# A change to a kernel

A Trainium2 kernel in raw Bass. Each change is traced through the code before it is run; then its result is given, and at the end why.

## The inputs

From the reference program:

~~~python
D_MODEL = 1024
BATCH = 1
SEQ = 512
DEPTH = 1
CHUNK = 64
CONV_DIM = D_MODEL // 2
CONV_WIDTH = 31
N_HEADS = 8
HEAD_DIM = 64
ATT_DIM = N_HEADS * HEAD_DIM
QBLOCK = 128
D_FF = ((8 * D_MODEL + 3 * 256 - 1) // (3 * 256)) * 256
EPS = 1e-6
IN_COLS = 2 * CONV_DIM + 3 * ATT_DIM + 2 * D_MODEL
MOBA_HEADS = D_MODEL // 128
MOBA_WIDTH = MOBA_HEADS * HEAD_DIM
DIFF_HEADS = D_MODEL // 256
DIFF_QK_WIDTH = DIFF_HEADS * 2 * HEAD_DIM
DIFF_VDIM = 2 * HEAD_DIM
DIFF_WIDTH = DIFF_HEADS * DIFF_VDIM
MIX_WIDTH = MOBA_WIDTH + DIFF_WIDTH
IN_WIDTH = 4 * MOBA_WIDTH + 2 * DIFF_QK_WIDTH + 2 * DIFF_WIDTH
MOBA_BLOCK = 256
MOBA_TOPK = 3
MOBA_QCHUNK = 32
DIFF_QBLOCK = 128
NORM_EPS = 1e-6
NEG_INF = -1e30
_drawn_inputs = setup_inputs
def setup_inputs(seed=0):
    out = dict(first_inputs(seed))
    for name, value in second_inputs(seed + 1).items():
        if name != "x":
            out[name + "_2"] = value
    return out
def setup_inputs(seed=0):
    import zlib
    import numpy as np
    out = dict(_drawn_inputs(seed))
    spreads = {}
    factors = {'conv_ln_b': 4.366,
     'b_conv_branch': 2.746,
     'norm_g_2': 7.524,
     'moba_q_norm_2': 8.0,
     'moba_k_norm_2': 8.0,
     'diff_q_norm_2': 8.0,
     'diff_k_norm_2': 8.0,
     'lambda_q1_2': 8.0,
     'lambda_k1_2': 6.279,
     'lambda_q2_2': 5.84,
     'lambda_k2_2': 8.0,
     'diff_subln_2': 8.0}
    for name, (base, spread) in spreads.items():
        noise = np.random.default_rng([zlib.crc32(name.encode()), seed]).standard_normal(out[name].shape)
        drawn = base * np.exp(spread * noise) if base else spread * noise
        out[name] = __import__('jax').numpy.asarray(drawn.astype(out[name].dtype))
    for name, factor in factors.items():
        out[name] = (out[name] * factor).astype(out[name].dtype)
    return out
~~~

## The kernel

This version passes the check below. Parts that the changes do not touch are left out, as marked.

~~~python
from contextlib import ExitStack
import numpy as np
import concourse.bass as bass
from concourse import mybir
F32 = mybir.dt.float32
F32R = mybir.dt.float32r
BF16 = mybir.dt.bfloat16
ALU = mybir.AluOpType
ACT = mybir.ActivationFunctionType
AX = mybir.AxisListType
P = 128
T = 512
D = 1024
KC = D // P
TB = T // P
CONV = 512
CC = CONV // P
# ... lines 18 to 23 left out
UNIT = KC * P
U_GLU, U_V, U_QK, U_LO, U_STEP = 0, 8, 12, 20, 24
U_AT, U_WO, U_UP, U_DN = 40, 44, 52, 96
U_Q2, U_VG, U_W2, UNITS = 120, 136, 152, 160
# ... lines 28 to 41 left out
        self.eng, self.sem, self.base, self.k, self.i, self.per = eng, sem, 0, 0, None, 0
# ... lines 43 to 46 left out
    def wait(self, back=0):
        n = self.base + self.k - back
        self.eng.wait_ge(self.sem, n if self.i is None else self.i * self.per + n)
    def enter(self, i, per, first=0):
        self.i, self.per = i, per
        self.base += self.k - first * per
        self.first, self.k = first, 0
# ... lines 54 to 57 left out
def two_layer_block(nc, xT, vecs, wstream, outT):
    with ExitStack() as ctx:
        at = {}
# ... lines 61 to 68 left out
        def sem(name):
            return ctx.enter_context(nc.semaphore(name))
        ones = place("ones", [P, P], F32)
        ident = place("ident", [P, P], F32)
        head_sel = place("head_sel", [P, 158], F32R)
        ncol = place("ncol", [P, 4, 4], F32)
# ... lines 75 to 80 left out
        a_hi = place("a_hi", [P, KC, T], F32R)
        a_lo = place("a_lo", [P, KC, T], F32R)
# ... lines 83 to 85 left out
        w_hi = place("w_hi", [P, 2, UNIT], F32R)
        w_lo = place("w_lo", [P, 2, UNIT], F32R)
# ... lines 88 to 92 left out
        scale_row = place("scale_row", [P, T], F32)
# ... lines 94 to 98 left out
            def put(name, shape, dt):
                size = int(np.prod(shape[1:])) * (2 if dt == BF16 else 4)
                t = place(name, shape, dt, pos[0])
                pos[0] += -(-size // 128) * 128
                assert pos[0] <= limit, (name, pos[0] - limit)
                return t
# ... lines 105 to 108 left out
        put = arena_map()
# ... lines 110 to 125 left out
        put = arena_map(at["q_hi"])
# ... lines 127 to 133 left out
        put = arena_map()
# ... lines 135 to 137 left out
        put = arena_map()
        h_hi = put("h_hi", [P, FC, T], F32R)
        h_lo = put("h_lo", [P, FC, T], F32R)
        put = arena_map(at["h_lo"] + 14 * 4 * T)
        wx_hi = put("wx_hi", [P, 2, UNIT], F32R)
        wx_lo = put("wx_lo", [P, 2, UNIT], F32R)
        put = arena_map(at["b_hi"])
        wy_hi = put("wy_hi", [P, 2, UNIT], F32R)
        wy_lo = put("wy_lo", [P, 2, UNIT], F32R)
        put = arena_map(at["a_hi"])
# ... lines 148 to 151 left out
        put = arena_map(at["a_hi"])
        ffo = put("ffo", [P, KC, T], F32)
        sq_f = put("sq_f", [P, KC, T], F32)
        put = arena_map()
        sq_f2 = put("sq_f2", [P, KC, T], F32)
        r_exp3 = put("r_exp3", [P, TB, P], F32)
        put = arena_map()
        y_qk = put("y_qk", [P, 16, T], F32)
        def y_at(j):
            return at["y_qk"] + 4 * T * j
        d_sq = place("d_sq", [P, T], F32, y_at(4))
        d_y = place("d_y", [P, T], F32, y_at(0))
        bias_h = place("bias_h", [P, T], F32, at["vec"] + 4 * VEC["lambdas"])
        assert at["bias_h"] + 4 * T <= at["scale_row"]
        dist = put("dist", [P, T], F32)
        bias_2 = put("bias_2", [P, T], F32)
        q2_hi = put("q2_hi", [P, T], F32R)
        q2_lo = put("q2_lo", [P, T], F32R)
# ... lines 170 to 176 stand in the diff
        pt_hi = put("pt_hi", [P, 1280], F32R)
        pt_lo = put("pt_lo", [P, 1280], F32R)
        att2 = put("att2", [P, 2, T], F32)
        v2_hi = put("v2_hi", [P, TB, P + 64], F32R)
        v2_lo = put("v2_lo", [P, TB, P + 64], F32R)
        vd_hi = put("vd_hi", [P, TB, P], F32R)
        vd_lo = put("vd_lo", [P, TB, P], F32R)
        rows_y = place("rows_y", [32, T], F32, at["bias_2"])
        rows_t = place("rows_t", [32, T], F32, at["d_v"])
        rows_hi = place("rows_hi", [P, T], F32R, at["rx_d"])
        rows_lo = place("rows_lo", [P, T], F32R, at["rx_m"])
        sq_q = place("sq_q", [P, KC, T], F32, at["pt_hi"])
# ... lines 189 to 207 left out
        ps = ctx.enter_context(nc.psum_tensor("ps", [P, 8, 512], F32))
# ... lines 209 to 213 left out
        hi_ready, lo_ready, units_done = sem("hi_ready"), sem("lo_ready"), sem("units_done")
# ... lines 215 to 225 left out
        pah_ready, pal_ready, lo_clamped = sem("pah_ready"), sem("pal_ready"), sem("lo_clamped")
        av_ready, att_hi_done, att_drained = sem("av_ready"), sem("att_hi_done"), sem("att_drained")
        taps_done, mean_ready, conv_y, ln_var, ln_root = (
# ... lines 229 to 236 stand in the diff
        nb_ready, nb_used = sem("nb_ready"), sem("nb_used")
        lam_sum, lam_exp = sem("lam_sum"), sem("lam_exp")
# ... lines 239 to 241 left out
        qk2_hi, qk2_lo, v2_hi_ready, v2_lo_ready = sem("qk2_hi"), sem("qk2_lo"), sem("v2_hi_ready"), sem("v2_lo_ready")
# ... lines 243 to 272 left out
        S_COL = (896, 1024, 512, 0)
# ... lines 274 to 280 left out
        def is_diff(c):
            return c % 2 == 0
        def chunk_of(c):
            return (4 if is_diff(c) else 0) + c // 2
        def tq_of(c, head=0):
            return 3 * (c // 2) + (0 if is_diff(c) else 1 + head)
        W2_ORDER = tuple(chunk_of(c) for c in range(KC))
        NORM_ORDER = tuple(j for first in range(2) for c in range(first, KC, 2) for j in (chunk_of(c), KC + chunk_of(c)))
# ... lines 289 to 297 stand in the diff
        def v_bank(c):
            return 0 if c == 1 else 7
        GATE_RANK = (1, 0, 3, 2, 5, 4, 6, 7)
        def half_of(c, head):
            return head if is_diff(c) else 1 - head
        def kind_of(c):
            return 0 if is_diff(c) else 1
# ... lines 305 to 310 stand in the diff
        SECOND_BANKS = (0, 1, 6, 3)
        @block.sync
        def _(sp_eng):
# ... lines 314 to 339 left out
            for j in range(KC):
                sp_eng.wait_ge(out_ready, j + 1)
# ... lines 342 to 344 left out
        def _(pe):
            def products(out, s_hi, s_lo, m_hi, m_lo, first=False, last=False):
                pe.matmul(out, s_hi, m_hi, start=first, stop=False, skip_group_check=True)
                pe.matmul(out, s_hi, m_lo, start=False, stop=False, skip_group_check=True)
                return pe.matmul(out, s_lo, m_hi, start=False, stop=last, skip_group_check=True)
            def unit_tile(n, slot, bank, m_hi, m_lo, chunks=KC, at_chunk=0, first=True, last=True, fresh=None, late=None, middle=None):
                pe.wait_ge(lo_ready, n + 1)
                for c in range(chunks):
# ... lines 353 to 359 left out
                    mm = products(ps[:, bank, :], w_hi[:, slot, w], w_lo[:, slot, w],
                                  m_hi[:, at_chunk + c, :], m_lo[:, at_chunk + c, :],
                                  first=first and c == 0, last=last and c == chunks - 1)
                mm.then_inc(units_done, 1)
# ... lines 364 to 380 left out
            def first_four(u0, t0, m_hi, m_lo, x_hi, x_lo, fresh):
# ... lines 382 to 384 left out
                def piece(k, c):
                    mm = products(ps[:, FIRST_BANKS[k], :], *weights(k, c), m_hi[:, c, :], m_lo[:, c, :],
                                  first=c == 0, last=c == KC - 1)
# ... lines 388 to 404 left out
            def token_tiles(u0):
                for u in range(4):
                    pe.wait_ge(lo_ready, u0 + u + 1)
                    for kk in range(2):
                        c = 2 * u + kk
                        for b in range(TB):
                            tok = slice(b * P, (b + 1) * P)
# ... lines 412 to 416 left out
            for c in range(KC):
# ... lines 418 to 421 left out
                mm = products(ps[:, 0, :], w_hi[:, 0, w], w_lo[:, 0, w], a_hi[:, c, :], a_lo[:, c, :],
                              first=c == 0, last=c == KC - 1)
            mm.then_inc(units_done, 1)
            for c in range(KC):
# ... lines 426 to 430 left out
                mm = products(ps[:, 1, :], w_hi[:, 1, w], w_lo[:, 1, w], a_hi[:, c, :], a_lo[:, c, :],
                              first=c == 0, last=c == KC - 1)
# ... lines 433 to 493 left out
            def half_tile(n, side, bank, m_hi, m_lo, at_chunk, chunks=range(CC)):
                for c in chunks:
                    w = slice((side * CC + c) * P, (side * CC + c + 1) * P)
                    mm = products(ps[:, bank, :], w_hi[:, n % 2, w], w_lo[:, n % 2, w], m_hi[:, at_chunk + c, :], m_lo[:, at_chunk + c, :],
                                  first=c == 0, last=c == CC - 1)
# ... lines 499 to 612 left out
            def query_half(u, half):
# ... lines 614 to 619 left out
                for k in range(4 * half, 4 * half + 4):
                    w = slice(k * P, (k + 1) * P)
                    mm = products(ps[:, bank, :], w_hi[:, n % 2, w], w_lo[:, n % 2, w], a_hi[:, k, :], a_lo[:, k, :],
                                  first=k == 0, last=k == KC - 1)
                if half:
                    mm.then_inc(units_done, 1)
# ... lines 626 to 628 left out
            def square_sums(first, last):
                for u in range(first, last):
                    if u == KC:
                        pe.wait_ge(nb_used, KC)
                    pe.wait_ge(sq2_lo, u + 1)
# ... lines 634 to 638 left out
                    if u % KC == KC - 1:
                        mm.then_inc(ssq_ready, 1)
            def norm_rows(first, last):
                pe.wait_ge(sel_ready, 1)
                for n in range(first, last):
# ... lines 644 to 647 left out
                    out = ps[:, 1 + n % 3, :]
                    sel = sel_t[:, NORM_ORDER[n], :]
# ... lines 650 to 683 stand in the diff
                if part == 0:
                    pe.wait_ge(qk2_lo, 2 * c + 2)
                if c or part:
                    pe.wait_ge(s2_biased, 8 * c + (-1, 1, 4)[part])
                halves = [slice(64 * half_of(c, head), 64 * half_of(c, head) + 64) for head in range(2)]
                for n, b in enumerate(PART_BLOCKS[part]):
                    tok, keys = slice(b * P, (b + 1) * P), slice(0, (b + 1) * P)
                    for t, (q2, k2) in enumerate(((q2_hi, k2_hi), (q2_hi, k2_lo), (q2_lo, k2_hi))):
                        for head, rows in enumerate(halves):
                            mm = pe.matmul(scores_of(part, head, b), q2[rows, tok], k2[rows, keys], start=n == 0 and t == 0,
                                           stop=False, skip_group_check=True)
                            if t == 2 and n == len(PART_BLOCKS[part]) - 1:
                                mm.then_inc(s2_ready, 1)
            def transposes(c, head=0):
# ... lines 698 to 710 left out
                for j in range(TB):
                    for b in range(j, TB):
                        src = S_COL[b] + j * P
# ... lines 714 to 716 left out
            def values2(c, head=0):
# ... lines 718 to 725 left out
                if head == 0:
                    pe.wait_ge(v2_lo_ready, max(c + 1, 2))
# ... lines 728 to 733 left out
                for j in range(TB):
                    width = (TB - j) * P
                    w = slice(P_COL[j], P_COL[j] + width)
                    mm = products(ps[:, OUT_BANK, j * P:T], v_hi2[:, j, :], v_lo2[:, j, :],
                                  pt_hi[:, w], pt_lo[:, w], first=j == 0 and head == 0)
                mm.then_inc(av2_ready, 1)
            def den_rows(c):
                pe.wait_ge(rx_ready, c + 1)
                pe.wait_ge(ptl_ready, tq_of(c, 1) + 1)
                for b in range(TB):
                    mm = pe.transpose(ps[:, PT_BANK, b * P:(b + 1) * P], rx_m[:, b, :], ident[:, :])
                mm.then_inc(row2_ready, 1)
            def gate_half(c, half):
                gate_part(c, 4 * half, 4 * half + 4)
            def gate_part(c, first, last):
                if c >= KC:
# ... lines 750 to 759 stand in the diff
                    mm = products(ps[:, GATE_BANK, :], w_hi[:, n % 2, w], w_lo[:, n % 2, w], a_hi[:, k, :], a_lo[:, k, :],
                                  first=k == 0)
                if last == KC:
                    mm.then_inc(units_done, 1)
            def square_sum(c):
# ... lines 765 to 769 left out
                for b in range(TB):
                    mm = pe.matmul(ps[:, OUT_BANK, b * P:(b + 1) * P], rx_d[:, b, :], ident[:, :], start=False,
                                   stop=b == TB - 1, skip_group_check=True)
                mm.then_inc(dss_ready, 1)
            def out_chunks(t, first, last):
                high, low = out_weights(t)
                if first == 0:
                    pe.wait_ge(lo_ready, U_W2 + t + 1)
                for n in range(first, last):
# ... lines 779 to 781 left out
                    mm = products(ps[:, W2_BANKS[t], :], high[:, w], low[:, w], b_hi[:, j, :], b_lo[:, j, :],
                                  first=n == 0, last=n == KC - 1)
                if last == KC:
                    mm.then_inc(units_done, 1)
# ... lines 786 to 800 left out
            value_half(0, 0)
            square_sums(8, 14)
            value_half(0, 1)
            scores2(0, 0)
# ... lines 805 to 854 stand in the diff
            transposes(KC - 1, 1)
            values2(KC - 1, 0)
# ... lines 857 to 870 left out
        def _(act):
            A = Steps(act, act_step)
            def split_weights(n4, k, width=UNIT):
                act.wait_ge(raw_loaded[k], (n4 + 1) * 16)
                if not (isinstance(n4, int) and n4 * 4 + k < 2):
                    act.wait_ge(units_done, n4 * 4 + (k - 1))
                act.activation(w_hi[:, k % 2, 0:width], w_raw[:, k, 0:width], ACT.Copy).then_inc(hi_ready, 1)
            def ahead(n4, k, width=UNIT):
                split_weights(n4 if k < 2 else n4 + 1, (k + 2) % 4, width)
            def std(q):
                act.wait_ge(var_ready, q + 1)
                act.activation(ncol[:, 0, :], ps[:, 6, TB:2 * TB], ACT.Sqrt).then_inc(std_ready, 1)
            def split_first(u, k, hi):
                act.wait_ge(raw_loaded[k], (u // 4 + 1) * 16)
                act.activation(hi, w_raw[:, k, :], ACT.Copy).then_inc(hi_ready, 1)
            def split_next(u, k):
                act.wait_ge(raw_loaded[k], (u // 4 + 2) * 16)
                act.wait_ge(units_done, u + k + 1)
                act.activation(w_hi[:, k, :], w_raw[:, k, :], ACT.Copy).then_inc(hi_ready, 1)
            def row(q, dst):
                act.wait_ge(row_ready, q + 1)
                act.activation(dst[:, :], ps[:, 7, :], ACT.Copy).then_inc(row_copied, 1)
            act.preload_act_table(ACT.Sqrt)
            act.wait_ge(gain_loaded, 16)
            for c in range(KC):
                act.wait_ge(x_loaded[c], 16)
                act.activation(a_hi[:, c, :], resid[:, c, :], ACT.Copy, scale=col("g_mix_pre", c)).then_inc(split_hi, 1)
                if c == 0:
                    act.wait_ge(half_loaded, 16)
                    act.activation(w_hi[:, 0, 0:UNIT // 2], w_raw[:, 0, 0:UNIT // 2], ACT.Copy).then_inc(half_hi, 1)
                if c == 2:
                    act.wait_ge(raw_loaded[0], 16)
                    act.activation(w_hi[:, 0, UNIT // 2:], w_raw[:, 0, UNIT // 2:], ACT.Copy).then_inc(half_hi, 1)
            act.wait_ge(raw_loaded[1], 16)
            act.activation(w_hi[:, 1, 0:UNIT // 2], w_raw[:, 1, 0:UNIT // 2], ACT.Copy).then_inc(half_hi, 1)
            act.activation(w_hi[:, 1, UNIT // 2:], w_raw[:, 1, UNIT // 2:], ACT.Copy).then_inc(hi_ready, 1)
# ... lines 907 to 927 left out
            def split_unit(n):
                split_weights(n // 4, n % 4)
            def stage_qk(c):
                act.wait_ge(tile_drained, CREDIT + T_QK + 2 * c + 2)
                if c:
                    act.wait_ge(z_ready, 2 * c)
                act.activation(q_hi[:, :], q_raw[:, c, :], ACT.Copy, scale=0.125).then_inc(stage_hi, 1)
                act.activation(k_hi[:, :], k_raw[:, c, :], ACT.Copy).then_inc(stage_hi, 1)
# ... lines 936 to 1116 left out
            for j in range(KC):
                for r in range(DN_UNITS):
                    m = DN_UNITS * j + r
                    if r == 2:
                        act.wait_ge(units_done, U_DN + m + 1)
# ... lines 1122 to 1127 left out
                    if m >= 22:
                        act.wait_ge(units_done, U_DN + m + 1)
# ... lines 1130 to 1135 left out
            def square_q(u):
                act.wait_ge(tile_drained, CREDIT + T_Q2 + u + 1)
                if u >= KC:
                    act.wait_ge(ssq_ready, 1)
                y = y_qk[:, y_of(u), :]
                act.activation(sq_high(u), y, ACT.Square)
                act.activation(sq_q[:, u % KC, :], y, ACT.Square).then_inc(sq2_hi, 1)
            def split_out(t):
# ... lines 1144 to 1149 left out
                else:
                    act.wait_ge(units_done, U_W2 + t - 4)
                act.activation(out_weights(t)[0], w_raw[:, k, :], ACT.Copy).then_inc(hi_ready, 1)
            def row_root(n):
# ... lines 1154 to 1156 left out
                act.activation(rows_y[:, :], rows_t[:, :], ACT.Exp, scale=-0.5).then_inc(rows_std, 1)
            def row_high(n):
# ... lines 1159 to 1162 left out
                act.activation(rows_hi[0:32, :], ps[0:32, ROWS_V[n], :], ACT.Copy).then_inc(rows_hi_ready, 1)
            def stage_qk2(c):
                if c >= KC:
                    return
                act.wait_ge(nb_used, (0 if is_diff(c) else KC) + 2 * (c // 2) + 2)
                if c:
                    act.wait_ge(s2_ready, 6 * c)
                j = chunk_of(c)
                act.activation(q2_hi[:, :], y_qk[:, j, :], ACT.Copy).then_inc(qk2_hi, 1)
                act.activation(k2_hi[:, :], y_qk[:, KC + j, :], ACT.Copy).then_inc(qk2_hi, 1)
# ... lines 1173 to 1186 stand in the diff
                n = 8 * c + PART_SCORES[part]
                for head in range(2):
                    for b in PART_BLOCKS[part]:
                        n += 1
                        act.wait_ge(s2_biased, n)
                        w = slice(S_COL[b], S_COL[b] + (b + 1) * P)
                        e = act.activation(s2[:, head, w], s2[:, head, w], ACT.Exp, scale=-1.0,
# ... lines 1194 to 1196 left out
            def high_probs(c, head=0):
# ... lines 1198 to 1203 left out
                act.activation(pt_hi[:, :], psf[:, PT_BANK * 512:PT_BANK * 512 + 1280], ACT.Copy).then_inc(pth_ready, 1)
            def gate_sigmoid(c):
# ... lines 1206 to 1211 left out
                act.activation(e, e, ACT.Exp, scale=-1.0).then_inc(gate_sig, 1)
# ... lines 1213 to 1215 left out
            def first_root(c):
# ... lines 1217 to 1219 left out
                act.activation(d_y[:, :], d_y[:, :], ACT.Exp, scale=-0.5).then_inc(drs_ready, 1)
            def high_mixed(c):
# ... lines 1222 to 1225 left out
                act.activation(b_hi[:, chunk_of(c), :], att2[:, c % 2, :], ACT.Copy).then_inc(split_hi, 1)
# ... lines 1227 to 1251 left out
            split_unit(v_unit(0))
            square_q(14)
            split_unit(v_unit(1))
            square_q(15)
            exponentials(0, 0)
            split_unit(g_unit(0))
            row_root(1)
            stage_v2(0)
# ... lines 1260 to 1284 stand in the diff
                square_out(c)
# ... lines 1286 to 1292 stand in the diff
                exponentials(c + 2, 1)
                stage_qk2(c + 3)
            high_probs(KC - 3, 1)
            exponentials(KC - 2, 2)
            split_unit(g_unit(KC - 1))
# ... lines 1298 to 1320 left out
        def _(dve):
# ... lines 1322 to 1326 left out
            def tt(out, in0, in1, op):
                return dve.tensor_tensor(out, in0, in1, op)
            def low(out, in0, high):
                return dve.tensor_tensor(out, in0, high.bitcast(F32), ALU.subtract)
            def low_scaled(out, in0, scale, high):
                return dve.scalar_tensor_tensor(out=out, in0=in0, scalar=scale, in1=high.bitcast(F32),
                                                op0=ALU.mult, op1=ALU.subtract)
# ... lines 1334 to 1342 left out
            def norm(q, count, r_exp):
                var, t, r = (ps[:, 6, n * TB:(n + 1) * TB] for n in (1, 2, 3))
                y = ncol[:, 1, :]
# ... lines 1346 to 1348 left out
                V.do(dve.reciprocal(y, ncol[:, 0, :]))
                V.wait()
                V.do(tt(t, var, y, ALU.mult))
                V.wait()
                V.do(dve.scalar_tensor_tensor(out=t, in0=t, scalar=-0.5, in1=y, op0=ALU.mult, op1=ALU.mult))
                V.wait()
                V.do(dve.scalar_tensor_tensor(out=r, in0=t, scalar=1.5, in1=y, op0=ALU.add, op1=ALU.mult))
                V.wait()
                dve.tensor_copy(r_exp[:, :, :], r.rearrange("p (b o) -> p b o", o=1).to_broadcast([P, TB, P])
# ... lines 1358 to 1363 stand in the diff
                V.wait()
                add = V.do if c < last else (lambda x: x.then_inc(acc_ready, 1))
                add(tt(sq[:, 0, :], sq[:, 0, :], sq[:, c, :], ALU.add))
            def half_low(n):
                k, at_half = n // 2, n % 2
                w = slice(at_half * UNIT // 2, (at_half + 1) * UNIT // 2)
                dve.wait_ge(half_hi, n + 1)
                low(w_lo[:, k, w], w_raw[:, k, w], w_hi[:, k, w]).then_inc(half_lo, 1)
            for c in range(KC):
                dve.wait_ge(split_hi, c + 1)
                low_scaled(a_lo[:, c, :], resid[:, c, :], col("g_mix_pre", c), a_hi[:, c, :]).then_inc(split_lo, 1)
# ... lines 1375 to 1381 left out
            def drain(dst, t, u, bank):
                dve.wait_ge(units_done, u + 1)
                tt(dst, ps[:, bank, :], scale_row[:, :], ALU.mult).then_inc(tile_drained, 1)
            dve.wait_ge(consts, CONSTS)
            dve.wait_ge(vec_loaded, 16)
            def some_taps(first, last):
                for n in range(first, last):
                    c, k = n // TAPS, n % TAPS
                    src, w = u_pad[:, c, k:k + T], col("conv_w", n)
# ... lines 1391 to 1404 left out
            def glu_drain(n):
                dst = glu_b if n % 2 else glu_a
                drain(dst[:, n // 2 % 2, :], n, n, GLU_BANKS[n])
# ... lines 1408 to 1410 left out
            def qk_drain(n):
                dst = k_raw if n % 2 else q_raw
                drain(dst[:, n // 2, :], None, U_QK + n, QK_BANKS[n % 2])
            def gate_drain(g):
                dst = g_lo8[:, g, :] if g < KC else g_hi8[:, g - KC, :]
                drain(dst, None, gate_unit(g), LO_BANKS[g] if g < 4 else 0)
            def qk_low(c):
                dve.wait_ge(stage_hi, 2 * c + 1)
                low_scaled(q_lo[:, :], q_raw[:, c, :], 0.125, q_hi[:, :]).then_inc(stage_lo, 1)
                dve.wait_ge(stage_hi, 2 * c + 2)
                low(k_lo[:, :], k_raw[:, c, :], k_hi[:, :]).then_inc(stage_lo, 1)
            def v_low(c):
                dve.wait_ge(vstage_hi, c + 1)
                low(v_lo[:, :, :], v_tok[:, :, c * P:(c + 1) * P], v_hi[:, :, :]).then_inc(vstage_lo, 1)
# ... lines 1425 to 1617 left out
            def up_pairs(i, banks):
                for kk in range(2):
# ... lines 1620 to 1624 left out
                    tt(up_h[:, kk, :], up_u[:, kk, :], up_s[:, kk, :], ALU.mult).then_inc(x_new, 1)
                    dve.wait_ge(split_hi, i * 2 + (3 * KC + CC + kk + 1))
                    low(chunk(h_lo, j), up_h[:, kk, :], chunk(h_hi, j)).then_inc(split_lo, 1)
# ... lines 1628 to 1645 left out
            def row_variance(n):
                dve.wait_ge(ssq_ready, n + 1)
# ... lines 1648 to 1657 left out
            def row_low(n):
                dve.wait_ge(rows_hi_ready, n + 1)
                low(rows_lo[0:32, :], ps[0:32, ROWS_V[n], :], rows_hi[0:32, :]).then_inc(rows_split, 1)
            gains = [small[:, 5:6]] * 4 + [small[:, 6:7]] * 4 + [col("moba_k")] * 4 + [col("diff_k")] * 4
            def scaled_rows(first, last):
                for n in range(first, last):
                    j = NORM_ORDER[n]
# ... lines 1665 to 1687 stand in the diff
                if is_diff(c):
                    if c:
# ... lines 1690 to 1695 left out
            def biased(c, part):
                if c >= KC:
                    return
                for head in range(2):
                    bias = bias_2 if head and not is_diff(c) else bias_h
                    V.wait()
                    dve.wait_ge(s2_ready, 6 * c + 2 * part + head + 1)
                    if part == 0 and head and not is_diff(c):
                        dve.wait_ge(p2_joined, c // 2 + 1)
                    elif part == 0 and c:
                        dve.wait_ge(pt_ready, tq_of(c - 1, head) + 1)
                    V.do(dve.memset(small[:, 24:25], 0.0))
                    for b in PART_BLOCKS[part]:
                        w = slice(S_COL[b], S_COL[b] + (b + 1) * P)
                        dve.tensor_tensor_reduce(out=s2[:, head, w], in0=scores_of(part, head, b), in1=bias[:, (3 - b) * P:T],
                                                 scale=1.0, scalar=3.0e38, op0=ALU.add, op1=ALU.min,
                                                 accum_out=smax[:, head, b:b + 1]).then_inc(s2_biased, 1)
# ... lines 1713 to 1737 left out
            def den_spread(c):
# ... lines 1739 to 1745 left out
                else:
                    r = den[:, 1, :, :].rearrange("p h (b o) -> p b h o", o=1).to_broadcast([P, TB, 2, 64])
                    dve.tensor_copy(by_heads(rx_m[:, :, :]), r).then_inc(rx_ready, 1)
            def low_probs(c, head=0):
# ... lines 1750 to 1752 left out
                low(pt_lo[:, :], psf[:, PT_BANK * 512:PT_BANK * 512 + 1280], pt_hi[:, :]).then_inc(ptl_ready, 1)
            def gate2_drain(c):
                if c >= KC:
                    return
                dve.wait_ge(units_done, g_unit(c) + 1)
                tt(gate_g[:, chunk_of(c), :], ps[:, GATE_BANK, :], scale_row[:, :], ALU.mult).then_inc(g_drained, 1)
            def gated(c):
# ... lines 1760 to 1763 left out
                tt(att2[:, 1, :], ps[:, OUT_BANK, :], gate_e[:, chunk_of(c), :], ALU.mult).then_inc(out_read, 1)
            def gate_row(c):
# ... lines 1766 to 1768 left out
                tt(g, ps[:, PT_BANK, :], g, ALU.mult).then_inc(row2_used, 1)
# ... lines 1770 to 1799 left out
            scaled_rows(5, 8)
            dve.wait_ge(dist_ready, 2)
# ... lines 1802 to 1808 stand in the diff
            row_newton(1)
# ... lines 1810 to 1837 stand in the diff
                slopes(c + 2)
                value_low(c + 2)
                variance(c)
# ... lines 1841 to 1854 stand in the diff
                    gated(c + 1)
            gated(KC - 1)
            for t in range(KC):
                dve.wait_ge(units_done, U_W2 + t + 1)
                tt(out_sb[:, t, :], ps[:, W2_BANKS[t], :], resid[:, t, :], ALU.add).then_inc(out_ready, 1)
        @block.gpsimd
        def _(pool):
            def low_weights(n4, k, width=UNIT):
                pool.wait_ge(hi_ready, n4 * 4 + (k + 1))
                pool.tensor_tensor(w_lo[:, k % 2, 0:width], w_raw[:, k, 0:width], w_hi[:, k % 2, 0:width].bitcast(F32),
# ... lines 1865 to 1868 left out
            pool.memset(ident[:, :], 0.0).then_inc(consts, 1)
# ... lines 1870 to 1902 left out
            def low_unit(n):
                low_weights(n // 4, n % 4)
# ... lines 1905 to 1993 left out
            def stage_qk(c):
                if c >= KC:
                    return
                j = chunk_of(c)
                for n, (dst, src, hi) in enumerate(((q2_lo, j, q2_hi), (k2_lo, KC + j, k2_hi))):
                    pool.wait_ge(qk2_hi, 2 * c + n + 1)
                    hold()
                    low_of(dst[:, :], y_qk[:, src, :], hi[:, :]).then_inc(qk2_lo, 1)
            def gate_clamp(c):
                j = chunk_of(c)
                pool.wait_ge(g_drained, c + 1)
# ... lines 2005 to 2019 left out
            def low_out(t):
                n, k = U_W2 + t, t % 4
                hi, lo = out_weights(t)
                pool.wait_ge(hi_ready, n + 1)
                pool.tensor_tensor(lo, w_raw[:, k, :], hi.bitcast(F32), ALU.subtract).then_inc(lo_ready, 1)
# ... lines 2025 to 2041 left out
            low_unit(U_Q2 + 13)
            square_low(11)
            low_unit(U_Q2 + 14)
            square_low(12)
            low_unit(U_Q2 + 15)
            square_low(13)
            low_unit(v_unit(0))
            square_low(14)
            low_unit(v_unit(1))
            square_low(15)
            low_unit(g_unit(0))
# ... lines 2053 to 2078 stand in the diff
            gate_clamp(KC - 2)
            gate_clamp(KC - 1)
            gate_silu(KC - 2)
# ... lines 2082 to 2090 left out
def _stream(w_in, w_conv_branch, w_att_branch, w_out, w_up, w_down, w_in_2, w_out_2):
# ... lines 2092 to 2112 left out
        padded[:, :FC * P] = x
        dn += [padded[:, n * UNIT:(n + 1) * UNIT] for n in range(DN_UNITS)]
    t2 = tiles(w_in_2)
# ... lines 2116 to 2122 stand in the diff
    return np.ascontiguousarray(np.stack(units))
def kernel(**inputs):
    import concourse.bacc as _bacc
# ... lines 2126 to 2131 left out
    both = [np.concatenate([a[n][0], a[n][0]])[:, None] for n in ("moba_q_norm_2", "moba_k_norm_2", "diff_q_norm_2", "diff_k_norm_2")]
# ... lines 2133 to 2149 left out
~~~

## The check

Each version is built for the chip and then run in the instruction-level simulator with its race detector on. The run must end, and the outputs must be finite and agree with the reference within bounds. A version can fail by a data race, a semaphore race, a deadlock, NaN or inf, wrong values, a read of memory that it has not written, or a refusal by the build. The simulator fills memory that was never written with NaN and refuses most reads of bytes that still belong to an earlier tile.

## Change 1, to the kernel above

~~~diff
--- before.py
+++ after.py
@@ -170,7 +170,6 @@
         k2_hi = put("k2_hi", [P, T], F32R)
         k2_lo = put("k2_lo", [P, T], F32R)
         s2 = put("s2", [P, 2, 1280], F32)
-        v_t = put("v_t", [P, T], F32)
         d_v = put("d_v", [P, T], F32)
         rx_d = put("rx_d", [P, TB, P], F32)
         rx_m = put("rx_m", [P, TB, P], F32)
@@ -229,8 +228,8 @@
             sem("taps_done"), sem("mean_ready"), sem("conv_y"), sem("ln_var"), sem("ln_root"))
         conv_sum = sem("conv_sum")
         conv_clamped, conv_sig, conv_act = sem("conv_clamped"), sem("conv_sig"), sem("conv_act")
-        sq2_hi, sq2_lo, vt_ready, vt_done, g_drained, out_ready = (
-            sem("sq2_hi"), sem("sq2_lo"), sem("vt_ready"), sem("vt_done"), sem("g_drained"), sem("out_ready"))
+        sq2_hi, sq2_lo, token_scale, g_drained, out_ready = (
+            sem("sq2_hi"), sem("sq2_lo"), sem("token_scale"), sem("g_drained"), sem("out_ready"))
         x_new, sel_ready, dist_ready = sem("x_new"), sem("sel_ready"), sem("dist_ready")
         ssq_ready, rows_var, rows_std, rows_ready = sem("ssq_ready"), sem("rows_var"), sem("rows_std"), sem("rows_ready")
         rows_zeroed, rows_hi_ready, rows_split = sem("rows_zeroed"), sem("rows_hi_ready"), sem("rows_split")
@@ -289,9 +288,9 @@
         def y_of(u):
             return (4 + u, 8 + u, u - 8, u - 4)[u // 4]
         def v_unit(c):
-            return U_VG + (c if c < 2 else 2 * c - 1)
+            return U_VG + (c if c < 2 else 2 * c)
         def g_unit(c):
-            return U_VG + (2 if c == 0 else 15 if c == KC - 1 else 2 * c + 2)
+            return U_VG + (2 if c == 0 else 2 * c + 1)
         def sq_high(u):
             return sq_hi[u % KC // 4][:, u % 4, :]
         ROWS_U, ROWS_V = (4, 1), (5, 2)
@@ -305,6 +304,11 @@
         def scores_of(part, head, b):
             at = 384 if b == 0 else 0
             return ps[:, PART_BANKS[part][head], at:at + (b + 1) * P]
+        def value_block(c, b, vd, v2):
+            src = ps[:, v_bank(c), b * P:(b + 1) * P]
+            if is_diff(c):
+                return vd[:, b, :], src
+            return v2[:, b, :].rearrange("p (h f) -> p h f", f=64)[:, 0:3:2, :], src.rearrange("p (h f) -> p h f", f=64)
         def by_heads(buf):
             return buf.rearrange("p b (h f) -> p b h f", f=64)
         FIRST_BANKS = (4, 5, 2, 3)
@@ -650,34 +654,25 @@
                     pe.matmul(out, sel, rows_hi[:, :], start=True, stop=False)
                     pe.matmul(out, sel, rows_lo[:, :], start=False, stop=True).then_inc(nb_ready, 1)
             def value_half(c, half):
+                value_part(c, 4 * half, 4 * half + 4)
+            def value_part(c, first, last):
                 if c >= KC:
                     return
                 n = v_unit(c)
-                if half == 0:
+                if first == 0:
                     if c < 2:
                         pe.wait_ge(tile_drained, CREDIT + T_Q2 + 15 + c)
-                    elif c == 2:
-                        pe.wait_ge(g_drained, 1)
                     else:
-                        pe.wait_ge(v2_lo_ready, c)
+                        pe.wait_ge(g_drained, c)
                     pe.wait_ge(lo_ready, n + 1)
-                for k in range(4 * half, 4 * half + 4):
+                for k in range(first, last):
                     w = slice(k * P, (k + 1) * P)
-                    mm = products(ps[:, v_bank(c), :], w_hi[:, n % 2, w], w_lo[:, n % 2, w], a_hi[:, k, :], a_lo[:, k, :],
-                                  first=k == 0, last=k == KC - 1)
-                if half:
+                    for b in range(TB):
+                        tok = slice(b * P, (b + 1) * P)
+                        mm = products(ps[:, v_bank(c), tok], a_hi[:, k, tok], a_lo[:, k, tok], w_hi[:, n % 2, w], w_lo[:, n % 2, w],
+                                      first=k == 0 and b == 0, last=k == KC - 1 and b == TB - 1)
+                if last == KC:
                     mm.then_inc(units_done, 1)
-            def value_transposes(c):
-                if c >= KC:
-                    return
-                pe.wait_ge(vt_ready, c + 1)
-                if c == 0:
-                    pe.wait_ge(ssq_ready, 2)
-                if c >= 2:
-                    pe.wait_ge(g_drained, c)
-                for b in range(TB):
-                    mm = pe.transpose(ps[:, v_bank(c), b * P:(b + 1) * P], v_t[:, b * P:(b + 1) * P], ident[:, :])
-                mm.then_inc(vt_done, 1)
             def scores2(c, part):
                 if c >= KC:
                     return
@@ -750,10 +745,10 @@
                     return
                 n = g_unit(c)
                 if first == 0:
-                    if c in (0, KC - 1):
+                    if c == 1:
+                        pe.wait_ge(g_drained, 1)
+                    else:
                         pe.wait_ge(v2_lo_ready, c + 1)
-                    else:
-                        pe.wait_ge(vt_ready, c + 2)
                     pe.wait_ge(lo_ready, n + 1)
                 for k in range(first, last):
                     w = slice(k * P, (k + 1) * P)
@@ -805,50 +800,47 @@
             square_sums(14, 16)
             scores2(0, 1)
             value_half(1, 0)
-            value_transposes(0)
             scores2(0, 2)
             value_half(1, 1)
             gate_half(0, 0)
-            value_transposes(1)
             norm_rows(8, 11)
             gate_half(0, 1)
             norm_rows(11, 14)
-            value_half(2, 0)
+            gate_half(1, 0)
             norm_rows(14, 16)
-            value_half(2, 1)
+            gate_half(1, 1)
             for c in range(0, KC, 2):
                 transposes(c)
-                if c:
-                    value_transposes(c + 1)
                 scores2(c + 1, 0)
                 if 0 < c < KC - 2:
+                    gate_half(c + 1, 0)
+                    gate_half(c + 1, 1)
+                    scores2(c + 1, 1)
                     value_half(c + 2, 0)
+                    scores2(c + 1, 2)
                     value_half(c + 2, 1)
+                else:
+                    filler = gate_half if c else value_half
+                    at = c + 1 if c else 2
+                    filler(at, 0)
                     scores2(c + 1, 1)
-                    gate_half(c + 1, 0)
-                    scores2(c + 1, 2)
-                    gate_half(c + 1, 1)
-                else:
-                    gate_half(c + 1, 0)
-                    scores2(c + 1, 1)
-                    gate_half(c + 1, 1)
+                    filler(at, 1)
                     scores2(c + 1, 2)
                 values2(c)
-                value_transposes(c + 2)
                 transposes(c + 1, 0)
                 if c + 2 < KC:
                     square_sum(c)
-                    value_half(c + 3, 0)
+                    gate_half(c + 2, 0)
                     scores2(c + 2, 0)
                     transposes(c + 1, 1)
                     scores2(c + 2, 1)
-                    value_half(c + 3, 1)
+                    gate_half(c + 2, 1)
                     scores2(c + 2, 2)
                     values2(c + 1, 0)
-                    gate_part(c + 2, 0, 5)
+                    value_part(c + 3, 0, 5)
                     values2(c + 1, 1)
                     den_rows(c + 1)
-                    gate_part(c + 2, 5, KC)
+                    value_part(c + 3, 5, KC)
             square_sum(KC - 2)
             pe.wait_ge(g_drained, KC)
             out_chunks(0, 0, KC - 2)
@@ -1173,14 +1165,16 @@
             def stage_v2(c):
                 if c >= KC:
                     return
-                act.wait_ge(vt_done, c + 1)
+                act.wait_ge(units_done, v_unit(c) + 1)
+                if c == 0:
+                    act.wait_ge(token_scale, 1)
+                    act.wait_ge(ssq_ready, 2)
                 if c > 1:
                     act.wait_ge(av2_ready, tq_of(c - 2, 1) + 1 if not is_diff(c) else tq_of(c - 2) + 1)
-                src = ps[:, v_bank(c), :].rearrange("p (b f) -> p b f", f=P)
-                if is_diff(c):
-                    act.activation(vd_hi[:, :, :], src, ACT.Copy).then_inc(v2_hi_ready, 1)
-                else:
-                    act.activation(by_heads(v2_hi[:, :, :])[:, :, 0:3:2, :], by_heads(src), ACT.Copy).then_inc(v2_hi_ready, 1)
+                for b in range(TB):
+                    dst, src = value_block(c, b, vd_hi, v2_hi)
+                    hi = act.activation(dst, src, ACT.Copy, scale=ncol[:, 2, b:b + 1])
+                hi.then_inc(v2_hi_ready, 1)
             def exponentials(c, part):
                 if c >= KC:
                     return
@@ -1260,25 +1254,25 @@
             row_high(1)
             exponentials(0, 1)
             exponentials(0, 2)
-            split_unit(v_unit(2))
+            split_unit(g_unit(1))
             stage_v2(1)
             stage_qk2(1)
-            split_unit(g_unit(1))
-            split_unit(v_unit(3))
+            split_unit(v_unit(2))
+            split_unit(g_unit(2))
             for c in range(0, KC - 2, 2):
                 if c:
                     high_probs(c - 1, 1)
                     exponentials(c, 2)
                     high_mixed(c - 2)
-                    split_unit(v_unit(c + 2))
                     split_unit(g_unit(c + 1))
                     stage_v2(c + 1)
+                    split_unit(v_unit(c + 2))
                 high_probs(c)
                 if c:
                     high_mixed(c - 1)
                 exponentials(c + 1, 0)
                 if c:
-                    split_unit(v_unit(c + 3))
+                    split_unit(g_unit(c + 2))
                 exponentials(c + 1, 1)
                 stage_qk2(c + 2)
                 exponentials(c + 1, 2)
@@ -1286,7 +1280,7 @@
                 stage_v2(c + 2)
                 high_probs(c + 1, 0)
                 gate_sigmoid(c + 1)
-                split_unit(g_unit(c + 2))
+                split_unit(v_unit(c + 3))
                 gate_sigmoid(c)
                 exponentials(c + 2, 0)
                 first_root(c)
@@ -1358,6 +1352,8 @@
                                 ).then_inc(rexp_ready, 1)
                 if q == 0:
                     dve.tensor_copy(ncol[:, 2, :], r)
+                elif q == 4:
+                    dve.tensor_copy(ncol[:, 2, :], r).then_inc(token_scale, 1)
             dve.sem_inc(tile_drained, CREDIT)
             def add_square(sq, n_sq, c, last=KC - 1):
                 dve.wait_ge(sq_ready, n_sq + c + 1)
@@ -1665,23 +1661,15 @@
                     dve.wait_ge(nb_ready, n + 1)
                     dve.scalar_tensor_tensor(out=y_qk[:, j, :], in0=ps[:, 1 + n % 3, :], scalar=gains[j], in1=y_qk[:, j, :],
                                              op0=ALU.mult, op1=ALU.mult).then_inc(nb_used, 1)
-            def value_drain(c):
-                if c >= KC:
-                    return
-                dve.wait_ge(units_done, v_unit(c) + 1)
-                if c:
-                    dve.wait_ge(vt_done, c)
-                tt(v_t[:, :], ps[:, v_bank(c), :], scale_row[:, :], ALU.mult).then_inc(vt_ready, 1)
             def value_low(c):
                 if c >= KC:
                     return
                 dve.wait_ge(v2_hi_ready, c + 1)
-                src = ps[:, v_bank(c), :].rearrange("p (b f) -> p b f", f=P)
-                if is_diff(c):
-                    low(vd_lo[:, :, :], src, vd_hi[:, :, :]).then_inc(v2_lo_ready, 1)
-                else:
-                    low(by_heads(v2_lo[:, :, :])[:, :, 0:3:2, :], by_heads(src), by_heads(v2_hi[:, :, :])[:, :, 0:3:2, :]
-                        ).then_inc(v2_lo_ready, 1)
+                for b in range(TB):
+                    dst, src = value_block(c, b, vd_lo, v2_lo)
+                    high, _ = value_block(c, b, vd_hi, v2_hi)
+                    lo = low_scaled(dst, src, ncol[:, 2, b:b + 1], high)
+                lo.then_inc(v2_lo_ready, 1)
             def slopes(c):
                 if c >= KC:
                     return
@@ -1802,7 +1790,6 @@
             slopes(0)
             for u in range(12, 16):
                 query_drain(u)
-            value_drain(0)
             biased(0, 0)
             row_variance(1)
             biased(0, 1)
@@ -1810,28 +1797,24 @@
             value_low(0)
             row_low(1)
             biased(0, 2)
-            value_drain(1)
             joined(0, (3, 2, 0, 1))
             scaled_rows(8, 11)
             gate2_drain(0)
             scaled_rows(11, 16)
             value_low(1)
             slopes(1)
-            value_drain(2)
+            gate2_drain(1)
             for c in range(0, KC, 2):
                 biased(c + 1, 0)
                 low_probs(c)
-                if c:
-                    value_drain(c + 2)
+                if 0 < c < KC - 2:
+                    gate2_drain(c + 1)
                 den_small(c)
                 den_spread(c)
                 biased(c + 1, 1)
-                if 0 < c < KC - 2:
-                    biased(c + 1, 2)
+                if c == KC - 2:
                     gate2_drain(c + 1)
-                else:
-                    gate2_drain(c + 1)
-                    biased(c + 1, 2)
+                biased(c + 1, 2)
                 raw_out(c)
                 den_small(c + 1)
                 den_spread(c + 1)
@@ -1841,14 +1824,13 @@
                 low_probs(c + 1, 0)
                 biased(c + 2, 0)
                 biased(c + 2, 1)
-                value_drain(c + 3)
+                gate2_drain(c + 2)
                 root(c)
                 biased(c + 2, 2)
                 low_probs(c + 1, 1)
                 joined(c + 2, (3, 2))
                 gate_row(c + 1)
                 joined(c + 2, (0, 1))
-                gate2_drain(c + 2)
                 slopes(c + 3)
                 value_low(c + 3)
                 if c + 2 < KC:
@@ -2053,26 +2035,26 @@
             pool.wait_ge(ssq_ready, 2)
             pool.memset(v2_hi[:, :, 64:P].bitcast(F32), 0.0).then_inc(gap_zeroed, 1)
             pool.memset(v2_lo[:, :, 64:P].bitcast(F32), 0.0).then_inc(gap_zeroed, 1)
+            low_unit(g_unit(1))
+            stage_qk(1)
             low_unit(v_unit(2))
-            stage_qk(1)
-            low_unit(g_unit(1))
-            low_unit(v_unit(3))
+            low_unit(g_unit(2))
             for c in range(0, KC - 2, 2):
                 if c:
-                    low_unit(v_unit(c + 3))
+                    low_unit(g_unit(c + 2))
                 gate_clamp(c)
                 gate_clamp(c + 1)
                 if c:
                     mixed_low(c - 1)
                 stage_qk(c + 2)
                 gate_silu(c + 1)
-                low_unit(g_unit(c + 2))
+                low_unit(v_unit(c + 3))
                 gate_silu(c)
                 gated_out(c)
                 if c + 4 < KC:
-                    low_unit(v_unit(c + 4))
+                    low_unit(g_unit(c + 3))
                 stage_qk(c + 3)
-                low_unit(g_unit(c + 3))
+                low_unit(v_unit(c + 4) if c + 4 < KC else g_unit(KC - 1))
                 mixed_low(c)
             mixed_low(KC - 3)
             low_out(0)
@@ -2116,7 +2098,7 @@
     q2 = [t2[x] for x in (18, 19, 16, 17, *range(20, 24), *range(8))]
     v2 = [t2[x] for i in range(4) for x in (24 + i, 8 + i)]
     g2 = [t2[x] for i in range(4) for x in (28 + i, 12 + i)]
-    vg2 = v2[0:2] + g2[0:1] + [x for i in range(2, KC) for x in (v2[i], g2[i - 1])] + g2[7:8]
+    vg2 = v2[0:2] + g2[0:2] + [x for i in range(2, KC) for x in (v2[i], g2[i])]
     w2 = list(tiles(w_out_2))
     units = glu + v + qk + g + ab + wo + up + dn + q2 + vg2 + w2
     assert len(units) == UNITS
~~~

### Trace

1. Hunks in order.
 - `v_t` (2048 B) goes, so every later `put` moves down 2048 B.
 - `vt_ready` and `vt_done` go; `token_scale` comes.
 - `v_unit` and `g_unit` are renumbered; `value_block` is new.
 - PE: `value_part` makes token-major products; `value_transposes` goes; the waits of `value_part` and `gate_part` change; the main sequence is reordered.
 - ACT: `stage_v2` becomes four scaled copies; the splits are reordered.
 - DVE: `norm` writes `ncol[:, 2, :]` at q 4; `value_drain` goes; `value_low` is scaled; the gate drains move.
 - Pool `low_unit` order and host `vg2` order change.

2. Unit numbers. `vg2` is now v0 v1 g0 g1 v2 g2 ... v7 g7, which is 2+2+12 = 16 units. Offsets: v0=0, v1=1, g0=2, g1=3, v2=4, g2=5, v7=14, g7=15. `2 * c` and `2 * c + 1` agree, and `U_VG`=136 is even, so from v2 on values use slot 0 and gates slot 1.

3. Does each engine use that order?
 - PE: v0, v1, g0, g1 before the loop. c=0: v2 (filler), g2, v3. c=2: g3, v4, g4, v5. c=4: g5, v6, g6, v7. c=6: g7.
 - ACT: v0 v1 g0 g1 v2 g2. c=0: v3. c=2: g3 v4 g4 v5. c=4: g5 v6 g6 v7. Then `split_unit(g_unit(KC - 1))`.
 - Pool: the same six, then v3 g3 v4; g4 v5 g5 v6; g6 v7 g7.
 All three agree, so the counted waits on `hi_ready`, `lo_ready` and `units_done` keep their meaning. A split of n waits for `units_done >= n - 1`, so unit n-2, the slot's former tenant, is finished.

4. Product shape. Stationary `a_hi[:, k, tok]` is [128 channels, 128 tokens]; moving `w_hi[:, n % 2, w]` is [128 channels, 128 outputs]. `lhsT.T @ rhs` is tokens by outputs, the layout the transposes used to make. `start` is set only at k=0, b=0. The Trainium skill's PSUM page says the flag clears the bits of the whole 2 KiB bank over the written quadrants, so blocks 1 to 3 at k=0 overwrite and later chunks add. No second start cuts into the sums. All 128 partitions are written.

5. Who shares bank 7? `GATE_BANK` is defined out of sight; the old waits fit gates and values alternating in one bank, so the stricter case is tested.
 - v0, then g0 waits `v2_lo_ready` 1; g1 waits `g_drained` 1; v2 waits `g_drained` 2.
 - g2 waits `v2_lo_ready` 3; v3 waits `g_drained` 3; g3 waits 4; v4 waits `g_drained` 4.
 - v7 waits `g_drained` 7; g7 waits `v2_lo_ready` 8.
 Each writer waits for the last reader of the bank before it. If the gates have a bank of their own, v3 still needs `value_low(2)` finished: on DVE it precedes `gate2_drain(2)`, which raises `g_drained` to 3, and the PSUM page calls that queue strict FIFO. ACT's read precedes through `v2_hi_ready`. v1 lies in bank 0 with its former wait `T_Q2 + 15 + c`.

6. Waits that went with `value_transposes`. `vt_ready` ordered the reads of `v_t`, which is gone. `ssq_ready` 2 now stands in `stage_v2(0)`, ahead of every ACT write of `vd_hi` and `v2_hi`. The wait for `vt_ready` 2 also happened to place `norm_rows(8, 11)` behind `biased(0, 2)`. Could those rows, in banks `1 + n % 3`, now overwrite scores not yet read? n=8 writes bank 3. `gate_half(0, 0)` now brings only `v2_lo_ready` 1, which DVE gives before `biased(0, 2)`. It would be a race if bank 3 were in `PART_BANKS[2]`; that table and `OUT_BANK` are left out. Second sums sit in banks 1 and 2 where the first sat in 4 and 5, which suggests scores in 4 and 5, but proves nothing for bank 3. Left open, no printed fault.

7. `token_scale`. At q 4, `r` is copied to `ncol[:, 2, :]` and the semaphore rises; `stage_v2(0)` waits for 1. The q==0 branch shows the same copy for layer one. Whether q 4 is the second layer's pre-norm rests on left-out calls; four norms in layer one (q 0 to 3) make it plausible. The copy reads bank 6 after `rexp_ready`. Does PE write bank 6 before that read ends? The query waits are left out, so nothing printed shows such a write.

8. `stage_v2` and `value_low` operands. An ACT Copy with a `[P, 1]` scale is already used with `col("g_mix_pre", c)`. `low_scaled` has one PSUM tensor, one SBUF tensor and a `[P, 1]` scalar, so it keeps within the one-PSUM-input rule. `value_block` for odd c takes thirds 0 and 2 of 192 columns against two halves of 128: both are [P, 2, 64]. Only the last of four carries the increment; ACT and VectorE queues are strict FIFO. DVE's reuse of its own `ncol` is ordered through `token_scale`, ACT and `v2_hi_ready`. Rewriting `vd_hi` at c=2 waits for `av2_ready` 1; the low half follows `v2_hi_ready`.

9. Deadlock at the start? PE: g0 complete, `norm_rows(11, 14)`, then g1 waits `g_drained` 1. DVE needs `scaled_rows(8, 11)`, whose rows PE issued earlier, then `gate2_drain(0)`; it does not need rows 14 and 15. ACT's split of g1 needs v1 finished and `exponentials(0, 2)`; both precede. `scaled_rows(11, 16)` then gets its last rows after `gate_half(1, 0)`. It moves.

10. Trip c=0. v2 waits `g_drained` 2, given before DVE's loop. g2 waits `v2_lo_ready` 3: `stage_v2(2)` needs v2 and `values2(0)`, both earlier on PE. `gate2_drain(2)` follows `biased(2, 1)`, and PE issues `gate_half(2, 1)` right after `scores2(2, 1)`. v3 then has `g_drained` 3.

11. Trip c=2. Pool's `low_unit(g3)` stands before `stage_qk(3)`, and `scores2(3, 0)` needs the latter. ACT's split of g3 needs g2's predecessor slots, `exponentials(2, 2)` and `high_mixed(0)`; `gated_out(0)` precedes on Pool. No cycle. `gate2_drain(3)` comes before `biased(3, 1)`, and PE runs both halves of g3 before `scores2(3, 1)`. v4 gets `g_drained` 4.

12. Trip c=6. g7 needs `value_low(7)`, which ends DVE's trip c=4. DVE does `biased(7, 1)`, `gate2_drain(7)`, `biased(7, 2)`; PE does gate, scores part 1, gate, scores part 2. They match.

13. Memory. Space shrinks by 2048 B. `rows_t`, `rows_hi`, `rows_lo` and `sq_q` follow their anchors, so their relations among one another stay. Overlap with older arena tenants depends on left-out placements; no printed line still names `v_t`.

14. Weighing. The unit order, bank handover and start flags close. The riskiest new access is v2 and later writing the shared bank 7; `pe.wait_ge(g_drained, c)` closes it. What remains is the hidden bank of step 6 and the bank 6 read of step 7, neither shown to fail. The forecast is a pass.

Verdict before the run: it passes the check (chance of passing: 80 in 100).

### Result

The version failed with a data race.

~~~text
PsumBankConflict: PSUM bank conflict (core 0): PE WRITE(ps) and the earlier DVE READ(ps) both use PSUM bank 6, partitions 0-31, and nothing orders them: the earlier instruction is DVE instruction #499 and engine PE is only synchronized with DVE instructions through #498.
Prior Instruction I-7410 : DVE TensorCopy out=[dt.float32@ncol_52_set+8:[[16, 128], [1, 4]]] in=[dt.float32@ps_set+3084:[[4096, 128], [1, 4]]]  update:S[token_scale]++1
Current Instruction I-2946 :  PE Matmult wait:S[lo_ready]>=127 out=[dt.float32@ps_set+3072:[[4096, 128], [1, 512]]] in=[dt.float32r@a_hi_59_set:[[4096, 128], [1, 512]], dt.float32r@w_hi_64_set:[[2048, 128], [1, 128]]] start_tensor_calc=True stop_tensor_calc=False tile_size=(128, 128) tile_position=(0, 0) 
~~~

## Trying a fix

Step 7 raised this doubt. DVE #499 is the `token_scale` copy at `ps_set+3084`; PE's order ends at #498, likely the `rexp_ready` copy, when the `lo_ready` 127 matmul starts bank 6. The copy needs to stand ahead of that signal; the q 0 copy has the same shape.

~~~diff
--- before.py
+++ after.py
@@ -1349,10 +1349,10 @@
                 V.do(dve.scalar_tensor_tensor(out=r, in0=t, scalar=1.5, in1=y, op0=ALU.add, op1=ALU.mult))
                 V.wait()
-                dve.tensor_copy(r_exp[:, :, :], r.rearrange("p (b o) -> p b o", o=1).to_broadcast([P, TB, P])
-                                ).then_inc(rexp_ready, 1)
                 if q == 0:
                     dve.tensor_copy(ncol[:, 2, :], r)
                 elif q == 4:
                     dve.tensor_copy(ncol[:, 2, :], r).then_inc(token_scale, 1)
+                dve.tensor_copy(r_exp[:, :, :], r.rearrange("p (b o) -> p b o", o=1).to_broadcast([P, TB, P])
+                                ).then_inc(rexp_ready, 1)
             dve.sem_inc(tile_drained, CREDIT)
             def add_square(sq, n_sq, c, last=KC - 1):
~~~

The `rexp_ready` copy becomes the last read of bank 6 in `norm`, so PE's existing order covers the `token_scale` copy too. Both copies still follow `V.wait()`, and no count changes. The order adds no wait and so no cycle. A second fault may be hidden, chiefly step 6's bank 3 or the reordered bank 7 handover, but the printed banks suggest that `norm_rows` and the scores lie apart. A pass is likely. Chance of passing: 83 in 100.

The patched version passed the check.

The run confirms that the conflict is gone and that the suspected bank 3 and bank 7 faults do not show; the patched version was not run on a chip. Moving the `token_scale` copy cures the fault with no wait added and no part of the change given up. The q 0 copy moved too, which the message did not require and no run tested alone. The printed `norm` issues no instruction between its two last copies at q 4, so #498 is the `rexp_ready` copy.

## Why change 1 failed

The Trainium skill's PSUM page gives the rule: a TensorE write and a VectorE read of one bank and quadrant must be ordered. Before the change, the r_exp copy was the last read of `r` that `norm` issued at q 4, so its `rexp_ready` increment covered every read of `r` there. `token_scale` orders ACT only.

The same page says that overlapping accesses raise `PSUM_COLLISION` and give wrong reads, and a full overwrite before the read would change the scale. A chip is exposed; whether these two meet in time is not run.

The trace in hindsight. Step 7 went wrong. It asked whether PE writes bank 6 before the new read ends, and closed with "nothing printed shows such a write". The printed `SECOND_BANKS = (0, 1, 6, 3)` names bank 6 beside `FIRST_BANKS = (4, 5, 2, 3)`, so a second group of four tiles likely includes it. The message's wait for `lo_ready` 127 fits this: it belongs to unit 126, which is `U_Q2` + 6, the third unit of the second four.

Step 14 carried the error on: it called the bank 7 writes the riskiest new access, while the one that failed was the bank 6 read.

Step 11's "g2's predecessor slots" is loose: the split of g3, unit 143, waits for `units_done` 142, so it needs g2 itself, unit 141, finished. Step 12's "ends" is loose too: `gated(c + 1)` follows `value_low(c + 3)` in that trip, which changes nothing for g7. Step 6's open question about bank 3 concerns lines that the repair leaves alone, and the patched version passed the check.

To carry over. When a change adds a PSUM access after the instruction that signals that an engine is finished with a bank, find the next access to that bank and quadrant by another engine and what makes it wait for the new one. A second signal that only a third engine waits for does not order it, unless that engine passes the order on.
